# A change to a kernel

A Trainium2 kernel in raw Bass. Each change is traced through the code before it is run; then its result is given, and at the end why.

## The inputs

From the reference program:

~~~python
D_MODEL = 2048
BATCH = 1
SEQ = 256
DEPTH = 1
N_MEM = 256
MLA_HEADS = 16
QK_NOPE_DIM = 128
QK_ROPE_DIM = 64
V_HEAD_DIM = 128
KV_LORA_RANK = 512
QK_HEAD_DIM = QK_NOPE_DIM + QK_ROPE_DIM
SOFTMAX_SCALE = QK_HEAD_DIM ** -0.5
ROPE_THETA = 10000.0
Q_BLOCK = 128
LRU_WIDTH = D_MODEL
LRU_BLOCKS = 16
LRU_BLOCK_DIM = LRU_WIDTH // LRU_BLOCKS
LRU_CONV_WIDTH = 4
LRU_C = 8.0
X_HEADS = 4
X_HEAD_DIM = 128
D_FF = 5632
FFN_CONV_WIDTH = 3
EPS = 1e-6
Q_COLS = MLA_HEADS * QK_HEAD_DIM
IN_SIZES = (Q_COLS, KV_LORA_RANK, QK_ROPE_DIM, LRU_WIDTH, LRU_WIDTH, D_MODEL, D_MODEL)
IN_COLS = sum(IN_SIZES)
IN_SPLIT_IDX = tuple(int(v) for v in np.cumsum(IN_SIZES)[:-1])
kernel_name = "hybrid_mla_rglru_gated_merge_layer"
~~~

The reference program's inputs, by name, type and shape:

~~~text
x: float32 [1, 256, 2048]
mem: float32 [1, 256, 2048]
positions: int32 [1, 256]
g_pre_mix: float32 [1, 2048]
g_post_mix: float32 [1, 2048]
w_in: float32 [1, 2048, 11840]
g_ckv: float32 [1, 512]
w_ukv: float32 [1, 512, 4096]
w_o_mla: float32 [1, 2048, 2048]
w_conv_lru: float32 [1, 4, 2048]
b_conv_lru: float32 [1, 2048]
w_rg: float32 [1, 16, 128, 128]
b_rg: float32 [1, 16, 128]
w_ig: float32 [1, 16, 128, 128]
b_ig: float32 [1, 16, 128]
lru_lambda: float32 [1, 2048]
w_o_lru: float32 [1, 2048, 2048]
w_out: float32 [1, 2048, 2048]
g_pre_x: float32 [1, 2048]
g_post_x: float32 [1, 2048]
g_mem: float32 [1, 2048]
w_cq: float32 [1, 2048, 512]
w_ck: float32 [1, 2048, 512]
w_cv: float32 [1, 2048, 512]
w_co: float32 [1, 512, 2048]
g_pre_ffn: float32 [1, 2048]
g_post_ffn: float32 [1, 2048]
w_up: float32 [1, 2048, 11264]
w_fconv: float32 [1, 3, 11264]
b_fconv: float32 [1, 11264]
w_down: float32 [1, 5632, 2048]
~~~

## The kernel

This version passes the check below. Parts that the changes do not touch are left out, as marked.

~~~python
from contextlib import ExitStack
import concourse.bass as bass
from concourse import mybir
F32 = mybir.dt.float32
F32R = mybir.dt.float32r
I32 = mybir.dt.int32
ALU = mybir.AluOpType
ACT = mybir.ActivationFunctionType
AX = mybir.AxisListType.X
P = 128
D = 2048
T = 256
KT = D // P
HEADS, NOPE, ROPE = 16, 128, 64
# ... lines 15 to 22 left out
SLOTS = 4
LEAD = 2
OFF_CKV = HEADS * QH
OFF_LX = OFF_CKV + RANK + ROPE
OFF_LY = OFF_LX + D
OFF_GM = OFF_LY + D
OFF_GL = OFF_GM + D
# ... lines 30 to 38 left out
TERMS = [(0, 0), (1, 0), (0, 1)]
XSCALE = 128 ** -0.5
Q_ORDER = [1, 2, 0]
NEG = -1e30
G_PRE_MIX, G_POST_MIX, G_PRE_X, G_POST_X, G_MEM, G_PRE_FFN, G_POST_FFN, B_CONV = range(0, 128, 16)
W_CONV, B_RG, B_IG, LAM, G_CKV = 128, 192, 208, 224, 240
W_F, B_F = 256, 640
class Phase:
    def __init__(self, after, trips, ends):
        self.trips, self.ends, self.n = trips, ends, len(ends)
        self.p0 = after.p_end if after else 0
        self.t0 = after.t_end if after else 0
        self.g0 = after.g_end if after else 0
        self.used, self.done, g = [], [], 0
        for e in ends:
            self.done += [g + j + 1 for j in range(e)]
            g += max(e, 1)
            self.used.append(g)
        self.steps, self.tiles = g, sum(ends)
        self.p_end = self.p0 + self.n * trips
        self.t_end = self.t0 + self.tiles * trips
        self.g_end = self.g0 + self.steps * trips
        assert self.n % SLOTS == 0
    def p(self, i, c):
        return i * self.n + self.p0 + c
    def t(self, i, j):
        return i * self.tiles + self.t0 + j
    def g(self, i, off):
        return i * self.steps + self.g0 + off
    def landed(self, i, c):
        return i * (16 * self.n // SLOTS) + 16 * ((self.p0 + c) // SLOTS + 1)
class Tally:
    def __init__(self, eng, sem):
        self.eng, self.sem, self.n, self.off = eng, sem, 0, 0
    def mark(self, ins):
        ins.then_inc(self.sem, 1)
        self.n += 1
        return ins
    def now(self):
        return self.off + self.n
    def wait(self):
        self.eng.wait_ge(self.sem, self.now())
    def link(self, ins):
        self.mark(ins)
        self.wait()
PH_A = Phase(None, 1, [0] * 7 + [1])
# ... lines 85 to 94 stand in the diff
PH_CV = Phase(PH_CQ, 1, [0, 2, 0, 2])
PH_CO = Phase(PH_CV, 1, [0] * 4)
PH_UP, PH_DN, _last = [], [], PH_CO
for _first, _count in GROUPS:
    PH_UP.append(Phase(_last, _count // 2, [0, 2, 0, 2]))
# ... lines 100 to 102 left out
def build(nc, a, out):
    def w3(ap):
        return ap.rearrange("(k p) c -> p k c", p=P)
    w_in, w_ukv, w_om, w_ol, w_out = (w3(a[n][0]) for n in ("w_in", "w_ukv", "w_o_mla", "w_o_lru", "w_out"))
# ... lines 107 to 113 left out
    with ExitStack() as ctx:
        def sb(name, shape, dt=F32):
            return ctx.enter_context(nc.sbuf_tensor(name, shape, dt))
        def sem(name):
            return ctx.enter_context(nc.semaphore(name))
        raw = sb("raw", [P, SLOTS, 2048])
        wsp = sb("wsp", [P, SLOTS, 2, 2048], F32R)
        hsp = sb("hsp", [P, KT, 2 * T], F32R)
        asp = sb("asp", [P, KT, 2 * T], F32R)
        big_a = sb("big_a", [P, KT, T])
        big_b = sb("big_b", [P, KT, T])
        scr = sb("scr", [P, 4096])
        cr = sb("cr", [P, 4, T])
# ... lines 127 to 133 left out
        st = sb("st", [P, 96])
        nst = sb("nst", [P, 4, 20])
        ps = ctx.enter_context(nc.psum_tensor("ps", [P, 8, 512], F32))
        def s(c, n=1):
            return scr[:, c * T:(c + n) * T]
        a_tok = big_a[:, :, :].rearrange("p (m k) t -> p m (k t)", m=2)
        b_tok = big_b[:, :, :].rearrange("p (m k) t -> p m (k t)", m=2)
# ... lines 141 to 151 left out
        PT = [scr[:, 2048 + 384 * e:2048 + 384 * e + 384] for e in range(2)]
        QRAW, QROPE, ROTT = s(11), s(12), s(13)
        QN = [s(14), s(15)]
        VC = scr[:, 768:1280].rearrange("p (m e d) -> p m e d", m=2, e=2)
        KC = [cur[:, e * T:(e + 1) * T] for e in range(2)]
# ... lines 157 to 163 stand in the diff
        g_res = scr[:, 4 * T:12 * T]
        junk, junk3 = ([scr[:, n * T:(n + 2) * T] for n in at] for at in ((0, 2), (12, 14)))
# ... lines 166 to 168 left out
        UR, UC = [s(0), s(1), s(4), s(5)], [s(2), s(3), s(6), s(7)]
        HID = [s(12), s(13)]
        landed = [sem(f"landed{n}") for n in range(SLOTS)]
        hi_done, lo_done, gemm_step = sem("hi_done"), sem("lo_done"), sem("gemm_step")
        cross_done, tile_out = sem("cross_done"), sem("tile_out")
        dve_self, pool_self = sem("dve_self"), sem("pool_self")
        x_in = [sem(f"x_in{n}") for n in range(8)]
        par_in, pos_in, gate_w_in, mem_in, x2_in = (
# ... lines 177 to 181 left out
        par_turned, par_ready = sem("par_turned"), sem("par_ready")
        x_sq, x_scaled, x_turned, x_hi, x_lo = (sem(n) for n in ("x_sq", "x_scaled", "x_turned", "x_hi", "x_lo"))
        ckv_mm, ckv_sq, ckv_out, ckv_scaled, ckv_turned, ckv_hi, ckv_lo = (
            sem(n) for n in ("ckv_mm", "ckv_sq", "ckv_out", "ckv_scaled", "ckv_turned", "ckv_hi", "ckv_lo"))
        var_ready, root_ready = sem("var_ready"), sem("root_ready")
        angle_ready, table_ready = sem("angle_ready"), sem("table_ready")
        rot_done, roped = sem("rot_done"), sem("roped")
# ... lines 189 to 200 stand in the diff
        g_mix_in, wo_mm, wo_sq, wo_gain = (sem(n) for n in ("g_mix_in", "wo_mm", "wo_sq", "wo_gain"))
        x2_out, x2_sq, x2_scale, x2_turned, x2_hi, x2_lo = (
            sem(n) for n in ("x2_out", "x2_sq", "x2_scale", "x2_turned", "x2_hi", "x2_lo"))
        g_x_in, co_mm, co_sq, co_gain, diag_made = (sem(n) for n in ("g_x_in", "co_mm", "co_sq", "co_gain", "diag_made"))
        x3_turned, x3_hi, x3_lo, x3_out, x3_sq, rr_mm = (
            sem(n) for n in ("x3_turned", "x3_hi", "x3_lo", "x3_out", "x3_sq", "rr_mm"))
# ... lines 207 to 222 left out
        def quarter(b):
            return slice(b * 512, (b + 1) * 512)
# ... lines 225 to 227 left out
        def load_rows(eng, rows):
            eng.wait_ge(prow_zero, 1)
            for tile, at, name in rows:
                src = a[name]
# ... lines 232 to 235 left out
                if name == "w_conv_lru":
                    src = src[0].rearrange("k (r c) -> (k r) c", c=P)
                elif name in ("b_rg", "b_ig"):
                    src = src[0]
                else:
                    src = src[0].rearrange("(r c) -> r c", c=P)
                n = src.shape[0]
                eng.dma_start(PROW[at:at + n, tile, :], src).then_inc(par_in, 16)
        def xst(h, n):
            at = 64 + 8 * h + 2 * n
            return st[:, at:at + 2]
        def col(base, m):
# ... lines 248 to 255 left out
        def rounds(eng, ph, body, first_apart=False, last_apart=False):
            first, n = int(first_apart), ph.trips - last_apart
            if first_apart:
                body(0)
            if n - first == 1:
                body(first)
            else:
                with eng.Fori(first, n) as i:
                    body(i)
            if last_apart:
                body(ph.trips - 1)
        @block.sync
        def _(sp):
            def piece(ph, i, c, k, cols, src):
                if not isinstance(i, int) or ph.p(i, c) >= SLOTS:
                    sp.wait_ge(lo_done, ph.p(i, c) - SLOTS + 1)
                slot = (ph.p0 + c) % SLOTS
                dst = raw[:, slot, 0:k * cols].rearrange("p (k c) -> p k c", k=k)
                sp.dma_start(dst, src).then_inc(landed[slot], 16)
            def wide(ph, i, c, w, col):
                h = KT // 2
                piece(ph, i, c, h, T, w[:, (c % 2) * h:(c % 2) * h + h, bass.ds(col, T)])
            def plain(ph, w, base=0):
                def body(i):
                    for c in range(4):
                        wide(ph, i, c, w, i * 512 + base + (c // 2) * T)
                rounds(sp, ph, body)
            def q_cols(ph, unit0):
                def body(i):
                    for c in range(4):
                        piece(ph, i, c, 4, 2 * QH, w_in[:, 4 * c:4 * c + 4, bass.ds(i * (2 * QH) + unit0 * 2 * QH, 2 * QH)])
# ... lines 287 to 299 left out
            sp.dma_start(invf[:, :], a["inv_freq"]).then_inc(pos_in, 16)
# ... lines 301 to 303 left out
            def ukv(i):
                for c in range(4):
# ... lines 306 to 323 stand in the diff
                piece(PH_WO, p // 4, p % 4, 2, 1024, w_out[:, k:k + 2, c0:c0 + 1024])
            plain(PH_CK, w_ck)
            plain(PH_CQ, w_cq)
            plain(PH_CV, w_cv)
            for c in range(4):
                piece(PH_CO, 0, c, 1, D, w_co[:, c:c + 1, :])
# ... lines 330 to 340 left out
            for m in range(2):
                for b in range(4):
                    sp.wait_ge(fin_out, 4 * m + b + 1)
                    cols = slice(b * 512, (b + 1) * 512)
# ... lines 345 to 347 left out
        def _(pe):
            last_in = {}
            def enter(ph, banks):
                need = max([last_in[b] + 1 for n, b in enumerate(banks)
                            if b in last_in and last_in[b] > ph.t0 + n - len(banks)] or [0])
                if need:
                    pe.wait_ge(tile_out, need)
                for n, b in enumerate(banks):
                    last_in[b] = ph.t_end - len(banks) + n
            def claim(ph, i, j, back=4):
                if not isinstance(i, int) or ph.t(i, j) >= back:
                    pe.wait_ge(tile_out, ph.t(i, j) + 1 - back)
            def arrive(ph, i, c):
                pe.wait_ge(lo_done, ph.p(i, c) + 1)
# ... lines 362 to 387 left out
            def wide_piece(ph, i, c, src, ready=None, paced=False):
                u, h = c // 2, c % 2
                arrive(ph, i, c)
                order = [(j, k) for k in range(8) for j in range(2)] if paced else [(j, k) for j in range(2) for k in range(8)]
                for j, k in order:
                    if k == 0 and h == 0:
                        claim(ph, i, 2 * u + j)
                    if ready and j == 0:
                        ready(8 * h + k)
                    f, l = h == 0 and k == 0, h == 1 and k == 7
                    feature_tile(ph, i, c, 2 * u + j, 2 * u + j, c, lambda part, _, k=k, j=j: wtile(c, part, 8, k, j * P),
                                 8 * h + k, 1, src, f, l, l or (h == 0 and j == 1 and k == 7))
            def wide_unit(ph, i, u, src, between=None, ready=None):
                for c in (2 * u, 2 * u + 1):
# ... lines 402 to 413 stand in the diff
                    pe.matmul(ps[:, 7, 0:P], ident[:, :], ident[:, :], start=True, stop=True)
            warm(11)
            pe.wait_ge(g_in0, 16)
            pe.transpose(ps[:, 4, 0:P], GROW, ident[:, :]).then_inc(g_turned, 1)
            def turn(src_tok, k, bank, col, done):
                for m in range(2):
                    mm = pe.transpose(ps[:, bank, col + m * P:col + (m + 1) * P], src_tok[:, m, k * P:(k + 1) * P], ident[:, :])
                mm.then_inc(done, 1)
# ... lines 422 to 496 left out
            def attention(u, between):
# ... lines 498 to 531 left out
                mm.then_inc(pv_done, 1)
            pe.wait_ge(tile_out, PH_Q0.t_end)
# ... lines 534 to 550 stand in the diff
                    if c != 2:
                        return
                    pe.wait_ge(gate_w_in, i * 32 + 32)
                    for e in range(2):
                        pe.wait_ge(conv_done, i * 2 + e + 1)
                        if not isinstance(i, int) or i:
                            pe.wait_ge(gates_act, i * 4)
                        for g in range(2):
                            mm = pe.matmul(ps[:, 4 + e, g * T:(g + 1) * T], GW[:, g, e, :], XC[e], start=True, stop=True)
                        mm.then_inc(gates_mm, 1)
                wide_unit(PH_LRU, i, 0, hsp)
# ... lines 562 to 602 stand in the diff
                    if k % 4 == 0:
                        pe.wait_ge(x2_out, k // 2 + 2)
# ... lines 605 to 748 left out
        def _(act):
            load_x(act, 1)
            def root(n, out_, in_, scale=1.0):
                act.wait_ge(var_ready, n)
                act.activation(out_, in_, ACT.Sqrt, scale=scale).then_inc(root_ready, 1)
            def hi(ph, i, c):
                p0 = ph.p0 + c
                if isinstance(i, int) and ph.p(i, c) >= PIECES:
                    return
                if c >= SLOTS and c - SLOTS < ph.n:
                    act.wait_ge(gemm_step, ph.g(i, ph.used[c - SLOTS]))
                elif not isinstance(i, int) or ph.g(i, 0) > 0:
                    act.wait_ge(gemm_step, ph.g(i, 0))
                act.wait_ge(landed[p0 % SLOTS], ph.landed(i, c))
                n = piece_size(ph, c)
                act.activation(wsp[:, p0 % SLOTS, 0, 0:n], raw[:, p0 % SLOTS, 0:n], ACT.Copy).then_inc(hi_done, 1)
            def cross(ph, i, j, slot=None, bank=None, scaled=None):
                slot = j % 4 if slot is None else slot
                bank = j % 4 if bank is None else bank
                act.wait_ge(gemm_step, ph.g(i, ph.done[j]))
                if not isinstance(i, int) or ph.t(i, j) >= 3:
                    act.wait_ge(tile_out, ph.t(i, j) - 2)
# ... lines 771 to 784 stand in the diff
                for m in range(2):
                    act.wait_ge(x_in[4 * m + b], 16)
                    act.activation(b_tok[:, m, quarter(b)], a_tok[:, m, quarter(b)], ACT.Square,
                                   accum_out=nst[:, 3, 4 * m + b:4 * m + b + 1]).then_inc(x_sq, 1)
# ... lines 789 to 837 left out
            def attention(u, ph, i, between):
# ... lines 839 to 843 left out
                for e in range(2):
                    act.wait_ge(neg_max, u * 2 + e + 1)
                    for q in range(2):
                        n = 2 * e + q
                        blk = PR[e][:, P * q:P * q + P * (q + 1)]
                        act.activation(blk, blk, ACT.Exp, bias=st[:, 12 + n:13 + n],
                                       accum_out=st[:, 16 + n:17 + n]).then_inc(exps_done, 1)
# ... lines 851 to 858 left out
                act.activation(asp[:, bass.ds(u * 2, 2), 0:T], ps[:, 6, :].rearrange("p (e t) -> p e t", e=2),
                               ACT.Copy).then_inc(o_hi, 1)
            def q_tiles(i, part):
                if part:
# ... lines 863 to 891 stand in the diff
                    act.activation(YY[e], YY[e], ACT.Gelu_apprx_tanh).then_inc(y_act, 1)
            def y_hi(i):
                for e in range(2):
                    act.wait_ge(hrg, i * 2 + e + 1)
                    act.activation(asp[:, bass.ds(i * 2 + e, 1), 0:T].rearrange("p a t -> p (a t)"), YY[e],
                                   ACT.Copy).then_inc(hrg_hi, 1)
            def lru(i):
# ... lines 899 to 919 left out
                if not isinstance(i, int) or i < ph.trips - 1:
                    for g, w in enumerate((w_rg, w_ig)):
                        act.dma_start(GW[:, g, :, :], w[:, bass.ds(i * 2 + 2, 2), :]).then_inc(gate_w_in, 16)
                hi(ph, i, 5)
                for e in range(2):
# ... lines 925 to 953 stand in the diff
                    act.activation(asp[:, k, 0:T], ps[:, 4 + (k // 2) % 4, (k % 2) * T:(k % 2 + 1) * T], ACT.Copy,
                                   scale=par[:, G_MEM + k:G_MEM + k + 1]).then_inc(mem_hi, 1)
            def square(out_, in_, norm, m, b):
                return act.activation(out_, in_, ACT.Square, accum_out=nst[:, norm, 4 * m + b:4 * m + b + 1])
# ... lines 958 to 964 left out
            def root2(n, norm, ms):
                root(n, nst[:, norm, 10 + ms.start:10 + ms.stop], nst[:, norm, 8 + ms.start:8 + ms.stop])
# ... lines 967 to 977 stand in the diff
            def x2_high(ks):
                for k in ks:
                    act.wait_ge(x2_turned, k - k % 2 + 2)
                    act.activation(hsp[:, k, 0:T], ps[:, 4 + (k // 2) % 4, (k % 2) * T:(k % 2 + 1) * T], ACT.Copy,
# ... lines 982 to 1115 left out
            for m in range(2):
                for b in range(4):
                    act.wait_ge(y_out, 8 * (len(GROUPS) - 1) + 4 * m + b + 1)
                    act.activation(sq_junk[:, b * 512:(b + 1) * 512], y_tok[:, m, b * 512:(b + 1) * 512], ACT.Square,
                                   accum_out=st[:, 40 + 4 * m + b:41 + 4 * m + b]).then_inc(fin_sq, 1)
                root(9 + m, st[:, 4 + m:5 + m], st[:, 2 + m:3 + m])
        @block.vector
        def _(dve):
            own = Tally(dve, dve_self)
            def lo(ph, i, c):
                p0 = ph.p0 + c
                if isinstance(i, int) and ph.p(i, c) >= PIECES:
                    return
                dve.wait_ge(hi_done, ph.p(i, c) + 1)
                n, slot = piece_size(ph, c), p0 % SLOTS
                dve.tensor_tensor(wsp[:, slot, 1, 0:n], raw[:, slot, 0:n], wsp[:, slot, 0, 0:n].bitcast(F32),
                                  ALU.subtract).then_inc(lo_done, 1)
            def add(ph, i, j, dst, slot=None, bank=None):
                slot = j % 4 if slot is None else slot
                bank = j % 4 if bank is None else bank
                dve.wait_ge(cross_done, ph.t(i, j) + 1)
                return dve.tensor_tensor(dst, ps[:, bank, 0:T], cr[:, slot, :], ALU.add)
            def tile_at(buf, m):
                return buf[:, bass.ds(m, 1), :].rearrange("p a t -> p (a t)")
            def small_rms(n, src_sem, count):
                dve.wait_ge(src_sem, count)
                dve.tensor_scalar(st[:, 2:4], st[:, 0:2], 1.0 / D, EPS, ALU.mult, ALU.add).then_inc(var_ready, 1)
                dve.wait_ge(root_ready, n)
                newton(st[:, 2:4], st[:, 4:6], st[:, 6:8], st[:, 26:28])
            def newton(v, root_, r0, r):
# ... lines 1146 to 1149 left out
                ins = dve.tensor_tensor(r, r, r0, ALU.mult)
# ... lines 1151 to 1198 left out
            for to in (0, 64):
                ins = dve.tensor_tensor(KRAW[to:to + 64, :], ps[64:P, 4, 0:T], cr[64:P, 3, :], ALU.add)
# ... lines 1201 to 1224 left out
            def rotate(n, dst, src):
# ... lines 1226 to 1228 left out
                dve.tensor_tensor(dst, dst, ROTT, ALU.add).then_inc(roped, 1)
            lo(PH_Q0, 0, 4)
            lo(PH_Q0, 0, 5)
            def q_out(ph, i):
                low, high = slice(0, 64), slice(64, P)
                moves = {1: [(low, QRAW, low), (high, QN[1], low)],
                         2: [(low, QN[1], high), (high, QRAW, high)]}
                for n, b in enumerate(Q_ORDER):
                    dve.wait_ge(cross_done, ph.t(i, n) + 1)
                    if b == 0:
                        ins = dve.tensor_tensor(QN[0], ps[:, b, 0:T], cr[:, n, :], ALU.add)
                    else:
                        for src, dst, to in moves[b]:
                            ins = dve.tensor_tensor(dst[to, :], ps[src, b, 0:T], cr[src, n, :], ALU.add)
                    ins.then_inc(tile_out, 1)
# ... lines 1244 to 1265 left out
            def attention(u, ph, i, between, per=0):
# ... lines 1267 to 1286 left out
                dve.tensor_tensor(asp[:, bass.ds(u * 2, 2), T:2 * T], ps[:, 6, :].rearrange("p (e t) -> p e t", e=2),
                                  asp[:, bass.ds(u * 2, 2), 0:T].bitcast(F32), ALU.subtract).then_inc(o_lo, 1)
            n0 = own.n
            dve.wait_ge(mask_made, 2)
# ... lines 1291 to 1323 stand in the diff
                own.n, own.off = n0, i * 8
                lo(ph, i, 2)
                lo(ph, i, 3)
                for e in range(2):
                    add(ph, i, e, XR[e]).then_inc(tile_out, 1)
# ... lines 1329 to 1332 left out
                for d in (1, 2, 3):
                    for e in range(2):
                        dve.wait_ge(dve_self, own.now() - 1 + (e if d == 3 else 0))
                        ins = dve.scalar_tensor_tensor(out=XC[e][:, d:T], in0=XR[e][:, 0:T - d],
# ... lines 1337 to 1358 left out
            def y_lo(i):
                for e in range(2):
                    dve.wait_ge(hrg_hi, i * 2 + e + 1)
                    m = asp[:, bass.ds(i * 2 + e, 1), :].rearrange("p a t -> p (a t)")
# ... lines 1363 to 1388 stand in the diff
                    dve.scalar_tensor_tensor(out=asp[:, k, T:2 * T], in0=ps[:, 4 + (k // 2) % 4, (k % 2) * T:(k % 2 + 1) * T],
                                             scalar=par[:, G_MEM + k:G_MEM + k + 1], in1=asp[:, k, 0:T].bitcast(F32),
                                             op0=ALU.mult, op1=ALU.subtract).then_inc(mem_lo, 1)
            def wo_gains(ns):
                for n in ns:
                    dve.wait_ge(wo_sq, n + 1)
                    m, cols = wo_cols(n)
                    dve.tensor_tensor(b_tok[:, m, cols], ps[:, n, :], g_res[:, cols], ALU.mult).then_inc(wo_gain, 1)
            def make_diag(norm, m):
                dve.tensor_scalar(diag[m], ident[:, :], nst[:, norm, 14 + m:15 + m], None, ALU.mult).then_inc(diag_made, 1)
# ... lines 1399 to 1406 stand in the diff
                    dve.wait_ge(mem_turned, KT)
                    wo_gains(range(4))
# ... lines 1409 to 1626 left out
        def _(pool):
# ... lines 1628 to 1639 left out
            def attention(u):
                if not isinstance(u, int):
                    pool.wait_ge(pv_done, u)
                pool.tensor_copy(cur[:, :].rearrange("p (e t) -> p e t", e=2), big_a[:, bass.ds(u * 2, 2), :]).then_inc(kv_cur, 1)
                pool.tensor_copy(scr[:, 768:1280].rearrange("p (m d) -> p m d", m=2), b_tok[:, :, bass.ds(u * T, T)]).then_inc(kv_cur, 1)
                for e in range(2):
                    pool.wait_ge(sums_inv, u * 2 + e + 1)
                    for q in range(2):
                        n = 2 * e + q
                        blk = PR[e][:, P * q:P * q + P * (q + 1)]
                        inv = st[:, 20 + n:21 + n].to_broadcast([P, P * (q + 1)])
                        pool.tensor_tensor(blk, blk, inv, ALU.mult).then_inc(probs_ready, 1)
# ... lines 1652 to 1655 left out
            n0 = own.n
# ... lines 1657 to 1661 left out
            def lru(i):
# ... lines 1663 to 1665 left out
                for e in range(2):
# ... lines 1667 to 1670 left out
                    own.mark(pool.tensor_tensor(SQT[e], SQT[e], RC[e], ALU.mult))
                    own.link(pool.tensor_scalar(RC[e], RC[e], 2.0, -1.0, ALU.mult, ALU.add))
                    pool.tensor_tensor(SQT[e], SQT[e], IG[e], ALU.mult).then_inc(lru_a, 1)
                assert own.n == n0 + 6
# ... lines 1675 to 1691 stand in the diff
                        done = i * 2 + f0 + e
                        pool.wait_ge(gelu_done, done + 1)
                        pool.wait_ge(up_conv, i * 4 + 2 * f0 + 2 + e + 1)
                        if not isinstance(i, int) or f0:
# ... lines 1696 to 1716 left out
~~~

## The check

Each version is built for the chip and then run in the instruction-level simulator with its race detector on. The run must end, and the outputs must be finite and agree with the reference within bounds. A version can fail by a data race, a semaphore race, a deadlock, NaN or inf, wrong values, a read of memory that it has not written, or a refusal by the build. The simulator fills memory that was never written with NaN and refuses most reads of bytes that still belong to an earlier tile.

## Change 1, to the kernel above

~~~diff
--- before.py
+++ after.py
@@ -85,10 +85,10 @@
 PH_Q0 = Phase(PH_A, 1, [0, 0, 0, 3])
 PH_UKV = Phase(PH_Q0, 2, [4] * 4)
 PH_Q = Phase(PH_UKV, HEADS // 2 - 1, [0, 0, 0, 3])
-PH_GM = Phase(PH_Q, 4, [0, 2, 0, 2])
-PH_OM = Phase(PH_GM, 4, [0, 2, 0, 2])
+PH_GM = Phase(PH_Q, 2, [0, 0, 0, 2] * 2)
+PH_OM = Phase(PH_GM, 2, [0, 0, 0, 2] * 2)
 PH_LRU = Phase(PH_OM, 8, [0, 2, 0, 2])
-PH_OL = Phase(PH_LRU, 8, [0, 2, 0, 2])
+PH_OL = Phase(PH_LRU, 4, [0, 0, 0, 2] * 2)
 PH_WO = Phase(PH_OL, 4, [0] * 4)
 PH_CK = Phase(PH_WO, 1, [0, 2, 0, 2])
 PH_CQ = Phase(PH_CK, 1, [0, 2, 0, 2])
@@ -157,7 +157,7 @@
         GW = cur[:, :].rearrange("p (g e j) -> p g e j", g=2, e=2)
         XR, XC, RG, IG = ([s(n), s(n + 1)] for n in (0, 2, 4, 6))
         TH, SQT, RC, YY = ([s(n), s(n + 1)] for n in (8, 10, 12, 14))
-        OL_O, OL_G = [s(0), s(1)], [s(2), s(3)]
+        OLG = [s(0, 2), s(2, 2)]
         CVT = scr[:, 0:4 * T].rearrange("p (m d) -> p m d", m=2)
         CKT = [s(12 + j) for j in range(4)]
         RR = s(11)
@@ -189,12 +189,11 @@
         scores_done, neg_max, exps_done, sums_inv, probs_ready, probs_turned, probs_copied, pv_done, o_hi, o_lo = (
             sem(n) for n in ("scores_done", "neg_max", "exps_done", "sums_inv", "probs_ready", "probs_turned",
                              "probs_copied", "pv_done", "o_hi", "o_lo"))
-        gate_done = sem("gate_done")
         conv_done, gates_mm, gates_act, lru_t, lru_root, lru_a, lru_scan, y_act, hrg, hrg_hi, hrg_lo = (
             sem(n) for n in ("conv_done", "gates_mm", "gates_act", "lru_t", "lru_root", "lru_a", "lru_scan",
                              "y_act", "hrg", "hrg_hi", "hrg_lo"))
         lru_rc = sem("lru_rc")
-        olg_sig, merged_out, m_hi, m_lo = sem("olg_sig"), sem("merged_out"), sem("m_hi"), sem("m_lo")
+        merged_out, m_turned, m_hi, m_lo = sem("merged_out"), sem("m_turned"), sem("m_hi"), sem("m_lo")
         mem_sq, mem_scaled, mem_turned, mem_hi, mem_lo = (
             sem(n) for n in ("mem_sq", "mem_scaled", "mem_turned", "mem_hi", "mem_lo"))
         rms_ready = sem("rms_ready")
@@ -306,18 +305,24 @@
                     piece(PH_UKV, i, c, RT, 512, w_ukv[:, :, bass.ds(i * 2048 + c * 512, 512)])
             rounds(sp, PH_UKV, ukv)
             q_cols(PH_Q, 1)
-            plain(PH_GM, w_in, OFF_GM)
-            plain(PH_OM, w_om)
+            def quarter_rows(ph, i, c, w, col):
+                piece(ph, i, c, 4, 512, w[:, 4 * (c % 4):4 * (c % 4) + 4, bass.ds(col, 512)])
+            def tokens(ph, w, base=0):
+                for i in range(ph.trips):
+                    for c in range(8):
+                        quarter_rows(ph, i, c, w, i * 1024 + base + (c // 4) * 512)
+            tokens(PH_GM, w_in, OFF_GM)
+            tokens(PH_OM, w_om)
             def lru(i):
                 for c in range(4):
                     wide(PH_LRU, i, c, w_in, i * T + (OFF_LX if c < 2 else OFF_LY))
             rounds(sp, PH_LRU, lru)
             def o_lru(i):
-                for c in range(4):
-                    if c < 2:
-                        wide(PH_OL, i, c, w_in, i * T + OFF_GL)
+                for c in range(8):
+                    if c < 4:
+                        quarter_rows(PH_OL, i, c, w_in, i * 512 + OFF_GL)
                     else:
-                        wide(PH_OL, i, c, w_ol, i * 2 * P)
+                        quarter_rows(PH_OL, i, c, w_ol, i * 512)
             rounds(sp, PH_OL, o_lru)
             for p in range(16):
                 k, c0 = 2 * (p % 8), (p // 8) * 1024
@@ -402,12 +407,22 @@
                     wide_piece(ph, i, c, src, ready, paced=ready is not None)
                     if between:
                         between(c)
-            def plain(ph, src):
-                enter(ph, [0, 1, 2, 3])
-                def body(i):
-                    for u in range(2):
-                        wide_unit(ph, i, u, src)
-                rounds(pe, ph, body)
+            def rows_mm(bank, src, k, m, c, cols, first, last):
+                for t, (part, low) in enumerate(TERMS):
+                    mm = pe.matmul(ps[:, bank, :], src[:, k, low * T + m * P:low * T + (m + 1) * P], wsp[:, c, part, cols],
+                                   start=(first and t == 0), stop=(last and t == 2))
+                return mm
+            def token_piece(ph, i, c, src, banks, back=4):
+                q, j0 = c % 4, 2 * (c // 4)
+                arrive(ph, i, c)
+                for m in range(2):
+                    if q == 0:
+                        claim(ph, i, j0 + m, back)
+                    for k in range(4):
+                        mm = rows_mm(banks[j0 % 4 + m], src, 4 * q + k, m, q, slice(k * 512, (k + 1) * 512),
+                                     q == 0 and k == 0, q == 3 and k == 3)
+                    if q == 3 or m == 1:
+                        mm.then_inc(gemm_step, 1)
             pe.wait_ge(consts_made, 2)
             def warm(count):
                 for _ in range(count):
@@ -534,17 +549,20 @@
             for n, b in enumerate(Q_ORDER):
                 last_in[b] = PH_Q.t_end - 3 + n
             rounds(pe, PH_Q, lambda i: attention(i, lambda c: q_piece(PH_Q, i, c)), first_apart=True)
-            enter(PH_GM, [0, 1, 2, 3])
-            def scores_read(k):
-                if k == 7:
-                    pe.wait_ge(neg_max, HEADS)
-            attention(HEADS // 2 - 1,
-                      lambda c: wide_piece(PH_GM, 0, c, hsp, ready=scores_read if c == 2 else None))
-            with pe.Fori(1, PH_GM.trips) as i:
-                for c in range(4):
-                    wide_piece(PH_GM, i, c, hsp)
+            gm_banks = [1, 2, 0, 3]
+            attention(HEADS // 2 - 1, lambda c: token_piece(PH_GM, 0, c, hsp, gm_banks, back=3))
+            pe.wait_ge(neg_max, HEADS)
+            for c in range(4, 8):
+                token_piece(PH_GM, 0, c, hsp, gm_banks, back=3)
+            for c in range(8):
+                token_piece(PH_GM, 1, c, hsp, gm_banks)
+            for n, b in enumerate(gm_banks):
+                last_in[b] = PH_GM.t_end - 4 + n
             pe.wait_ge(o_lo, HEADS // 2)
-            plain(PH_OM, asp)
+            enter(PH_OM, [0, 1, 2, 3])
+            for i in range(PH_OM.trips):
+                for c in range(8):
+                    token_piece(PH_OM, i, c, asp, [0, 1, 2, 3])
             enter(PH_LRU, [0, 1, 2, 3])
             def lru(i):
                 def gates(c):
@@ -562,41 +580,54 @@
                 wide_unit(PH_LRU, i, 1, hsp, between=gates)
             rounds(pe, PH_LRU, lru, first_apart=True)
             enter(PH_OL, [0, 1, 2, 3])
+            def turn_merged(ks):
+                for k in ks:
+                    if k % 4 == 0:
+                        pe.wait_ge(merged_out, 2 * (k // 4) + 2)
+                    if k >= 8 and k % 2 == 0:
+                        pe.wait_ge(m_lo, k - 6)
+                    turn(a_tok, k, 4 + k // 2 % 4, (k % 2) * T, m_turned)
             def o_lru(i):
-                wide_unit(PH_OL, i, 0, hsp)
-                pe.wait_ge(hrg_lo, KT)
-                wide_unit(PH_OL, i, 1, asp)
-            rounds(pe, PH_OL, o_lru)
-            def rows_mm(bank, src, k, m, c, cols, first, last):
-                for t, (part, low) in enumerate(TERMS):
-                    mm = pe.matmul(ps[:, bank, :], src[:, k, low * T + m * P:low * T + (m + 1) * P], wsp[:, c, part, cols],
-                                   start=(first and t == 0), stop=(last and t == 2))
-                return mm
+                last = isinstance(i, int) and i == PH_OL.trips - 1
+                for c in range(8):
+                    if c == 4:
+                        pe.wait_ge(hrg_lo, KT)
+                    token_piece(PH_OL, i, c, hsp if c < 4 else asp, [0, 1, 2, 3])
+                    if last and c == 3:
+                        pe.wait_ge(gates_act, 2 * KT)
+                        turn_merged(range(8))
+                    if last and c == 5:
+                        turn_merged(range(8, 12))
+            rounds(pe, PH_OL, o_lru, first_apart=True, last_apart=True)
             def turn_mem(ks):
                 for k in ks:
+                    if k == 0:
+                        pe.wait_ge(m_lo, KT)
                     if k >= 8 and k % 2 == 0:
                         pe.wait_ge(mem_lo, k - 6)
                     turn(b_tok, k, 4 + k // 2 % 4, (k % 2) * T, mem_turned)
             for p in range(16):
                 arrive(PH_WO, p // 4, p % 4)
                 if p < 8:
-                    pe.wait_ge(m_lo, p + 1)
+                    pe.wait_ge(m_lo, 2 * p + 2)
                 if p == 8:
                     pe.wait_ge(mem_lo, KT)
-                for k in (2 * (p % 8), 2 * (p % 8) + 1):
-                    for m in range(2):
-                        if p == 0 and k == 0:
-                            pe.wait_ge(tile_out, PH_OL.t_end - 2 + 2 * m)
-                        for b in range(2):
-                            at = (k % 2) * 1024 + b * 512
-                            mm = rows_mm(4 * (p // 8) + 2 * m + b, hsp, k, m, p % 4, slice(at, at + 512), k == 0, k == KT - 1)
-                            if k == KT - 1 and (m, b) != (1, 1):
-                                mm.then_inc(wo_mm, 1)
+                pair = (2 * (p % 8), 2 * (p % 8) + 1)
+                for m, k in [(m, k) for m in range(2) for k in pair] if p == 0 else [(m, k) for k in pair for m in range(2)]:
+                    if p == 0 and k == 0:
+                        pe.wait_ge(tile_out, PH_OL.t_end - 2 + 2 * m)
+                    for b in range(2):
+                        at = (k % 2) * 1024 + b * 512
+                        mm = rows_mm(4 * (p // 8) + 2 * m + b, hsp, k, m, p % 4, slice(at, at + 512), k == 0, k == KT - 1)
+                        if k == KT - 1 and (m, b) != (1, 1):
+                            mm.then_inc(wo_mm, 1)
                 mm.then_inc(gemm_step, 1)
                 if p == 0:
+                    turn_merged(range(12, KT))
+                if p == 2:
                     pe.wait_ge(mem_scaled, 2)
                     turn_mem(range(8))
-                if p == 3:
+                if p == 5:
                     turn_mem(range(8, KT))
             def turn_x2(c):
                 for k in X2_TURNS[c]:
@@ -771,14 +802,10 @@
                 if scaled is not None:
                     act.wait_ge(up_ready, scaled)
                 act.activation(cr[:, slot, :], ps[:, bank, T:2 * T], ACT.Copy).then_inc(cross_done, 1)
-            def plain(ph):
-                def body(i):
-                    for c in range(4):
-                        hi(ph, i, c + LEAD)
-                        if c % 2:
-                            for e in range(2):
-                                cross(ph, i, c - 1 + e)
-                rounds(act, ph, body)
+            def gate(ph, i, j, bank, dst):
+                act.wait_ge(gemm_step, ph.g(i, ph.done[j]))
+                act.wait_ge(tile_out, ph.t(i, j))
+                act.activation(dst, ps[:, bank, :], ACT.Sigmoid).then_inc(tile_out, 1)
             act.wait_ge(consts_made, 1)
             act.activation(st[:, 95:96], ones[:, 0:1], ACT.Sqrt)
             for b in range(4):
@@ -863,29 +890,30 @@
                     for n, b in enumerate(Q_ORDER):
                         cross(PH_Q, i, n, slot=n, bank=b)
             rounds(act, PH_Q, lambda i: attention(i, PH_Q, i, lambda part: q_tiles(i, part)))
-            def gm_tiles(i, part):
-                for e in range(2):
-                    cross(PH_GM, i, 2 * part + e)
-                for e in range(2):
-                    act.wait_ge(tile_out, PH_GM.t(i, 2 * part + e + 1))
-                    m = big_a[:, bass.ds(i * 4 + 2 * part + e, 1), :].rearrange("p a t -> p (a t)")
-                    act.activation(m, m, ACT.Sigmoid).then_inc(gate_done, 1)
-            attention(HEADS // 2 - 1, PH_GM, 0, lambda part: gm_tiles(0, part))
+            def gm_gates(i, half):
+                for m in range(2):
+                    gate(PH_GM, i, 2 * half + m, [1, 2, 0, 3][2 * half + m], a_tok[:, m, quarter(2 * i + half)])
+            attention(HEADS // 2 - 1, PH_GM, 0, lambda part: part and gm_gates(0, 0))
             for m in range(2):
                 act.dma_start(b_tok[:, m, :], mem_tok[:, m, :]).then_inc(mem_in, 16)
             for g, w in enumerate((w_rg, w_ig)):
                 act.dma_start(GW[:, g, :, :], w[:, 0:2, :]).then_inc(gate_w_in, 16)
-            with act.Fori(1, PH_GM.trips) as i:
-                for part in range(2):
-                    hi(PH_GM, i, 2 * part + 2)
-                    hi(PH_GM, i, 2 * part + 3)
-                    gm_tiles(i, part)
-            act.wait_ge(mem_in, 32)
-            for m in range(2):
-                act.activation(scr[:, 2048:4096], b_tok[:, m, :], ACT.Square, accum_out=st[:, m:m + 1]).then_inc(mem_sq, 1)
-                act.wait_ge(mem_sq, m + 1)
-            root(3, st[:, 4:6], st[:, 2:4])
-            plain(PH_OM)
+            for c in range(4, 8):
+                hi(PH_GM, 0, c + LEAD)
+            gm_gates(0, 1)
+            for c in range(8):
+                hi(PH_GM, 1, c + LEAD)
+                if c % 4 == 3:
+                    gm_gates(1, c // 4)
+            for i in range(PH_OM.trips):
+                for c in range(8):
+                    hi(PH_OM, i, c + LEAD)
+                    if i == 0 and c < 2:
+                        act.wait_ge(mem_in, 32)
+                        act.activation(scr[:, 2048:4096], b_tok[:, c, :], ACT.Square, accum_out=st[:, c:c + 1]).then_inc(mem_sq, 1)
+                        act.wait_ge(mem_sq, c + 1)
+                    if i == 0 and c == 2:
+                        root(3, st[:, 4:6], st[:, 2:4])
             def y_gelu(i):
                 for e in range(2):
                     act.wait_ge(tile_out, PH_LRU.t(i, 0) + 3 + e)
@@ -925,29 +953,27 @@
                     cross(ph, i, 2 + e)
             rounds(act, PH_LRU, lru, first_apart=True, last_apart=True)
             y_gelu(PH_LRU.trips - 1)
-            def merged_hi(pairs):
-                for k in pairs:
-                    act.wait_ge(gemm_step, PH_OL.g(PH_OL.trips - 1, PH_OL.used[1]))
-                    act.wait_ge(merged_out, 2 * k + 2)
-                    act.activation(hsp[:, 2 * k:2 * k + 2, 0:T], big_a[:, 2 * k:2 * k + 2, :], ACT.Copy).then_inc(m_hi, 1)
+            def merged_hi(ks):
+                for k in ks:
+                    act.wait_ge(m_turned, k - k % 2 + 2)
+                    act.activation(hsp[:, k, 0:T], ps[:, 4 + k // 2 % 4, (k % 2) * T:(k % 2 + 1) * T], ACT.Copy).then_inc(m_hi, 1)
             def o_lru(i):
                 first, last = (isinstance(i, int) and i == n for n in (0, PH_OL.trips - 1))
-                for c in range(4):
+                for c in range(8):
                     hi(PH_OL, i, c + LEAD)
                     if first and c == 0:
                         y_hi(PH_LRU.trips - 1)
                         act.dma_start(g_res, a["g_post_mix"].to_broadcast([P, D])).then_inc(g_mix_in, 16)
-                    if last and c >= 2:
-                        merged_hi(range(4) if c == 2 else range(4, 7))
-                    if c % 2:
-                        for e in range(2):
-                            cross(PH_OL, i, c - 1 + e)
-                    if c == 1:
-                        for e in range(2):
-                            act.wait_ge(tile_out, PH_OL.t(i, e) + 1)
-                            act.activation(OL_G[e], OL_G[e], ACT.Sigmoid).then_inc(olg_sig, 1)
+                    if c == 3:
+                        if not first:
+                            act.wait_ge(merged_out, i * 2)
+                        for m in range(2):
+                            gate(PH_OL, i, m, m, OLG[m])
+                    if last and c == 4:
+                        merged_hi(range(8))
+                    if last and c == 6:
+                        merged_hi(range(8, 12))
             rounds(act, PH_OL, o_lru, first_apart=True, last_apart=True)
-            merged_hi([7])
             def mem_high(ks):
                 for k in ks:
                     act.wait_ge(mem_turned, k - k % 2 + 2)
@@ -967,11 +993,13 @@
             for p in range(16):
                 hi(PH_WO, p // 4, p % 4 + LEAD)
                 if p == 1:
+                    merged_hi(range(12, KT))
+                if p == 3:
                     mem_high(range(8))
+                if p == 6:
+                    mem_high(range(8, KT))
                 if p == 4:
-                    mem_high(range(8, KT))
-                if p == 5:
-                    act.wait_ge(m_lo, KT // 2)
+                    act.wait_ge(m_lo, KT)
                     act.dma_start(a_tok, x_tok).then_inc(x2_in, 16)
                 if p == 8:
                     wo_square(range(4))
@@ -1291,33 +1319,28 @@
             rounds(dve, PH_Q, lambda i: attention(i, PH_Q, i, lambda part: part and q_out(PH_Q, i), 8))
             assert own.n == n0 + 8
             own.n, own.off = n0 + 8 * PH_Q.trips, 0
-            def gm_tiles(i, part):
-                for e in range(2):
-                    add(PH_GM, i, 2 * part + e, tile_at(big_a, i * 4 + 2 * part + e)).then_inc(tile_out, 1)
-            attention(HEADS // 2 - 1, PH_GM, 0, lambda part: gm_tiles(0, part))
-            with dve.Fori(1, PH_GM.trips) as i:
-                for part in range(2):
-                    lo(PH_GM, i, 2 * part + 2)
-                    lo(PH_GM, i, 2 * part + 3)
-                    gm_tiles(i, part)
-            small_rms(3, mem_sq, 2)
-            for m in range(2):
-                dve.tensor_scalar(b_tok[:, m, :], b_tok[:, m, :], st[:, 26 + m:27 + m], None, ALU.mult).then_inc(mem_scaled, 1)
-            dve.wait_ge(gate_done, KT)
-            n0 = own.n
-            def om(i):
-                own.n, own.off = n0, i * 4
-                for c in range(4):
+            attention(HEADS // 2 - 1, PH_GM, 0, lambda part: None)
+            for c in range(4, 8):
+                lo(PH_GM, 0, c + LEAD)
+            for c in range(8):
+                lo(PH_GM, 1, c + LEAD)
+            def gated(i, half):
+                for m in range(2):
+                    j = 2 * half + m
+                    dve.wait_ge(gemm_step, PH_OM.g(i, PH_OM.done[j]))
+                    dve.wait_ge(tile_out, PH_OM.t(i, j))
+                    g = a_tok[:, m, quarter(2 * i + half)]
+                    dve.tensor_tensor(g, g, ps[:, j, :], ALU.mult).then_inc(tile_out, 1)
+            for i in range(PH_OM.trips):
+                for c in range(8):
                     lo(PH_OM, i, c + LEAD)
-                    if c % 2:
-                        for e in range(2):
-                            own.mark(add(PH_OM, i, c - 1 + e, cr[:, c - 1 + e, :]))
-                        for e in range(2):
-                            dve.wait_ge(dve_self, own.now() - 1 + e)
-                            g = tile_at(big_a, i * 4 + c - 1 + e)
-                            dve.tensor_tensor(g, g, cr[:, c - 1 + e, :], ALU.mult).then_inc(tile_out, 1)
-            rounds(dve, PH_OM, om)
-            own.n, own.off = n0 + 4 * PH_OM.trips, 0
+                    if i == 0 and c == 2:
+                        small_rms(3, mem_sq, 2)
+                    if i == 0 and c in (4, 5):
+                        m = c - 4
+                        dve.tensor_scalar(b_tok[:, m, :], b_tok[:, m, :], st[:, 26 + m:27 + m], None, ALU.mult).then_inc(mem_scaled, 1)
+                    if c % 4 == 3:
+                        gated(i, c // 4)
             n0 = own.n
             def lru(i):
                 ph = PH_LRU
@@ -1363,26 +1386,30 @@
                     dve.tensor_tensor(m[:, T:2 * T], YY[e], m[:, 0:T].bitcast(F32), ALU.subtract).then_inc(hrg_lo, 1)
             rounds(dve, PH_LRU, lru, first_apart=True)
             own.n, own.off = n0 + 8 * PH_LRU.trips, 0
-            def merged_lo(pairs):
-                for k in pairs:
-                    dve.wait_ge(m_hi, k + 1)
-                    dve.tensor_tensor(hsp[:, 2 * k:2 * k + 2, T:2 * T], big_a[:, 2 * k:2 * k + 2, :],
-                                      hsp[:, 2 * k:2 * k + 2, 0:T].bitcast(F32), ALU.subtract).then_inc(m_lo, 1)
+            def merged_lo(ks):
+                for k in ks:
+                    dve.wait_ge(m_hi, k - k % 2 + 2)
+                    dve.tensor_tensor(hsp[:, k, T:2 * T], ps[:, 4 + k // 2 % 4, (k % 2) * T:(k % 2 + 1) * T],
+                                      hsp[:, k, 0:T].bitcast(F32), ALU.subtract).then_inc(m_lo, 1)
             def o_lru(i):
                 first, last = (isinstance(i, int) and i == n for n in (0, PH_OL.trips - 1))
-                for c in range(4):
+                for c in range(8):
                     lo(PH_OL, i, c + LEAD)
                     if first and c == 0:
                         y_lo(PH_LRU.trips - 1)
-                    if last and c >= 2:
-                        merged_lo(range(4) if c == 2 else range(4, 7))
-                    if c % 2:
-                        if not first:
-                            dve.wait_ge(merged_out, i * 2)
-                        for e in range(2):
-                            add(PH_OL, i, c - 1 + e, (OL_G if c == 1 else OL_O)[e]).then_inc(tile_out, 1)
+                    if last and c == 4:
+                        merged_lo(range(8))
+                    if last and c == 6:
+                        merged_lo(range(8, 12))
+                for m in range(2):
+                    dve.wait_ge(gemm_step, PH_OL.g(i, PH_OL.done[2 + m]))
+                    dve.wait_ge(tile_out, PH_OL.t(i, 2 + m))
+                    dve.tensor_tensor(OLG[m], OLG[m], ps[:, 2 + m, :], ALU.mult).then_inc(tile_out, 1)
+                for m in range(2):
+                    dve.wait_ge(tile_out, PH_OL.t(i, 2 + m) + 1)
+                    g = a_tok[:, m, bass.ds(i * 512, 512)]
+                    dve.tensor_tensor(g, g, OLG[m], ALU.add).then_inc(merged_out, 1)
             rounds(dve, PH_OL, o_lru, first_apart=True, last_apart=True)
-            merged_lo([7])
             def mem_low(ks):
                 for k in ks:
                     dve.wait_ge(mem_hi, k - k % 2 + 2)
@@ -1399,8 +1426,10 @@
             for p in range(16):
                 lo(PH_WO, p // 4, p % 4 + LEAD)
                 if p == 1:
+                    merged_lo(range(12, KT))
+                if p == 3:
                     mem_low(range(8))
-                if p == 4:
+                if p == 6:
                     mem_low(range(8, KT))
                 if p == 8:
                     dve.wait_ge(g_mix_in, 16)
@@ -1675,17 +1704,6 @@
             rounds(pool, PH_LRU, lru, first_apart=True)
             y_mult(PH_LRU.trips - 1)
             own.n, own.off = n0 + 6 * PH_LRU.trips, 0
-            n1 = own.n
-            def o_lru(i):
-                own.n, own.off = n1, i * 2
-                for e in range(2):
-                    pool.wait_ge(olg_sig, i * 2 + e + 1)
-                    pool.wait_ge(tile_out, PH_OL.t(i, 2 + e) + 1)
-                    own.link(pool.tensor_tensor(OL_O[e], OL_O[e], OL_G[e], ALU.mult))
-                    g = big_a[:, bass.ds(i * 2 + e, 1), :].rearrange("p a t -> p (a t)")
-                    pool.tensor_tensor(g, g, OL_O[e], ALU.add).then_inc(merged_out, 1)
-            rounds(pool, PH_OL, o_lru)
-            own.n, own.off = n1 + 2 * PH_OL.trips, 0
             for (f0, fn), up in zip(GROUPS, PH_UP):
                 def up_round(i):
                     for e in range(2):
~~~

### Trace

1. Hunks in order.
- Phases: PH_GM and PH_OM become 2 trips of 8 pieces, PH_OL becomes 4 trips of 8, each with ends `[0,0,0,2]*2`.
- Buffers: `OLG` replaces `OL_O` and `OL_G`, in s(0..3).
- Semaphores: `gate_done` and `olg_sig` go, `m_turned` comes.
- SP: weight pieces become 4 k-rows × 512 columns.
- PE: `rows_mm` moves up. `token_piece` drives banks 0-3. `turn_merged` uses banks 4-7. WO order and waits change.
- ACT: `gate` reads a bank into `a_tok` or `OLG`. Memory squares move into OM. `merged_hi` reads PSUM.
- DVE: `gated`, the OL multiply and add, and `merged_lo` from PSUM.
- Pool: its `o_lru` is removed.

2. Phase arithmetic. The ends give used = [1,2,3,5,6,7,8,10], done = [4,5,9,10], steps 10, tiles 4. `token_piece` increments `gemm_step` once for q=0,1,2 and twice for q=3, so 10 per trip, with m=0 at 4 and m=1 at 5. Pieces: GM 16 before and after, OM 16, OL 32. Slots are `c % 4`, since every n is a multiple of 4. A piece holds 4·512 = 2048 elements, as 8·256 did. `piece_size` is not printed.

3. Is a weight slot overwritten early? `hi(ph,i,c)` for c=4..9 waits used[c-4]: c=9 waits used[5]=7, exactly the step of piece 5, which held that slot. For c=2,3 it waits g(i,0), all earlier work. `raw` is held by `lo_done`. Closed.

4. Layout. GM trip i, half h loads columns i·1024+h·512 and the gate writes `quarter(2*i+half)`: the same columns. The stationary is `src[:, k, low*T+m*P...]`, so the output is tokens × 512 columns, one full bank. OL loads i·512 and adds into `a_tok[:, m, ds(i*512,512)]`. TERMS gives hi·hi, lo·hi and hi·lo as before.

5. GM inside attention 7. Banks are [1,2,0,3]; the last Q tiles sat in 1,2,0 at t0-3..t0-1. Claim with back=3: j=0 waits t0-2, j=1 t0-1, j=2 t0, j=3 t0+1. Each covers its bank's last Q tile, and bank 3's older tile is under `pe.wait_ge(tile_out, PH_Q0.t_end)`. Do scores share bank 3? The attention body is left out; `pe.wait_ge(neg_max, HEADS)` now stands before the first write to banks 0 and 3, while banks 1 and 2 carry Q tiles beside attention in every earlier unit.

6. Does a gate overwrite K data still needed? Gates (0,0) write quarter 0 of `a_tok`, big_a rows 0,1,8,9. Pool's unit 7 copy reads rows 14,15, which only gate (1,1) writes, after attention has ended. Closed by the row numbers and by the `gemm_step` wait in `gate`.

7. `tile_out` now has two incrementers. ACT's `gate` waits `tile_out >= t(i,j)` before making it t+1. DVE waits t(i,2+m) before its own increment. In OL trip 0 the first gate waits for all LRU tiles; trip 1 waits for both DVE tiles of trip 0. Every increment follows the previous value, so no wait can be met by a different order.

8. OM. PE `enter` finds bank 3's last tile at t_end-1 and waits for all GM tiles. DVE `gated` waits done[j] and t(i,j); the gate values in `a_tok` precede that count. Memory norm: ACT squares at c=0,1 after `mem_in`. The junk at scr 2048:4096 follows `hi(PH_OM,0,2)`, which waits for all GM steps and so for the attention matmuls ahead of them on PE. DVE waits mem_sq 2, raises `var_ready`; ACT's `root(3)` follows hi(4), which needs only PE piece 0. PE piece 0 needs GM gates and `o_lo`, both already issued. No cycle. The Newton tally stays plain Python counting with off 0, and `n0` is taken afterwards.

9. OL data hazards. OLG[0] and OLG[1] lie on XR and XC. ACT writes them first at c=3 of trip 0, after `y_hi(7)` waited for both last `hrg`, which come after the scans and so after every read of XC. Later trips wait `merged_out >= 2i`, both adds of the previous trip. DVE's product waits for both gates through t(i,2), and the add waits t(i,2+m)+1, its own completed multiply. This matters because the Trainium skill's VectorE page says that DRAIN does not make a same-engine read-after-write safe. `g_res` starts at 4T, past OLG's end.

10. Merged transposes. At c=3 of trip 3, PE waits gates_act 32 = 8 trips·4, freeing banks 4 and 5. k=0..7 needs merged_out 4, from trips 0 and 1. k=8..11 needs 6, and m_lo 2 and 4 for banks 4 and 5. k=12..15 needs 8, and m_lo 6 and 8 for banks 6 and 7. ACT waits for both turns of a bank (m_turned k+2 for even k); DVE waits m_hi for both. Thus no two engines meet in one bank, the collision the Trainium skill's PSUM page warns of.

11. Is `hsp` overwritten while the gate GEMM reads it? The last `hsp` read of OL is piece 3 of trip 3; transposes come after it on PE. The Trainium skill's TensorE page states that matmuls start and complete in program order, and ACT waits `m_turned`. Closed.

12. Deadlock trace of trip 3. PE's turns at c=3 come after its gate increments, so ACT can gate. ACT at c=4 does hi(6) (used[2]=3) and then merged_hi; DVE likewise. PE after c=5 needs merged_out 6, from trip 2, and m_lo up to 4. ACT at c=6 waits used[4]=6, PE piece 4. DVE's final multiply comes after lo(9). Each awaited action is earlier.

13. WO. p=0 for m=0 waits t_end-2, freeing banks 0 and 1; m=1 waits t_end, freeing 2 and 3. Piece p waits m_lo 2p+2. Turns 12..15 follow p=0, ACT and DVE serve them at p=1, before p=6 needs 14. turn_mem waits m_lo 16 before bank 4 is reused. ACT's mem_high at p=3 and p=6 comes after PE's turns at p=2 and p=5. hi(WO,1,2) at p=4 needs pieces 0..3, whose splits are ready. The x2 DMA into `a_tok` waits m_lo 16, behind every transpose read.

14. Removed Pool block: its tally returns to n0+6·8, matching the increments made, and the merge work now sits on DVE. Operands: one PSUM input per VectorE instruction, no PSUM on Pool, 512 fp32 per matmul. Leftover uses of deleted names in unprinted lines cannot be checked.

15. The riskiest access is ACT's and DVE's shared use of banks 4-7 for merged transposes, closed by `act.wait_ge(m_turned, k - k % 2 + 2)`, `dve.wait_ge(m_hi, k - k % 2 + 2)` and `pe.wait_ge(m_lo, k - 6)`. No fault was found in the printed lines; the forecast is a pass, with residual risk in the hidden attention banks and `piece_size`.

Verdict before the run: it passes the check (chance of passing: 83 in 100).

### Result

The version deadlocked.

~~~text
DeadlockException: Deadlock detected!
simulate(): machine quiescent with 62 timeline(s) still parked — deadlock:
  core 0 I-10710: parked on SemWait { wait: SyncWait { sync_type: semaphore, id: 165, ant_name: Some("gates_act"), wait_mode: sem_ge_imm, wait_value: Some(2), wait_reg: None }, receive_overhead_ns: 35 }
  core 0 I-10904: parked on SemWait { wait: SyncWait { sync_type: semaphore, id: 105, ant_name: Some("lo_done"), wait_mode: sem_ge_reg, wait_value: None, wait_reg: Some("SP_tmp_250") }, receive_overhead_ns: 0 }
  core 0 I-2481: parked on SemWait { wait: SyncWait { sync_type: semaphore, id: 163, ant_name: Some("conv_done"), wait_mode: sem_ge_imm, wait_value: Some(1), wait_reg: None }, receive_overhead_ns: 29 }
[cut]
~~~

## Trying a fix

The printed part of the message, which is cut, shows waits for `conv_done` 1, `gates_act` 2 and, with a register count, `lo_done`. The first is PE's in trip 0 of the LRU phase. DVE must pass `add` before convolving, and `add` waits `cross_done` for `ph.t(i, j) + 1`. `t` counts every tile, but `cross_done` rises only in `cross`. Change 1 replaced the GM calls by `gate` and dropped those of `plain(PH_OM)`: 16 tiles raise nothing, so `PH_LRU.t0 + 1` is out of reach. OL skips another 16 before CK. A repair that keeps the tile count must supply both sixteens before the next `add`. Since left-out lines likely wait by tile number too, the count is kept, two per gate, all on ACT. Sharing it with DVE would leave OM increments unordered against early LRU ones.

~~~diff
--- before.py
+++ after.py
@@ -806,5 +806,7 @@
                 act.wait_ge(gemm_step, ph.g(i, ph.done[j]))
                 act.wait_ge(tile_out, ph.t(i, j))
-                act.activation(dst, ps[:, bank, :], ACT.Sigmoid).then_inc(tile_out, 1)
+                for cols in (slice(0, P), slice(P, 2 * P)):
+                    act.activation(dst[:, cols], ps[:, bank, cols], ACT.Sigmoid).then_inc(cross_done, 1)
+                act.activation(dst[:, T:2 * T], ps[:, bank, T:2 * T], ACT.Sigmoid).then_inc(tile_out, 1)
             act.wait_ge(consts_made, 1)
             act.activation(st[:, 95:96], ones[:, 0:1], ACT.Sqrt)
~~~

Eight GM gates give 16 `cross_done` increments for the 16 GM and OM tiles; eight OL gates do the same for OL. The three pieces cover all 512 columns, and `tile_out` still rises once, on the last. The new risk is that consumers rely on ACT finishing its pieces in order, as `q_out` relies on DVE. A greater risk is a race or left-out dependency after the LRU phase that the deadlock hid. Chance of passing: 77 in 100.

The patched version passed the check.

The run confirms that `cross_done` keeps up with the tile index again; it was not made on a chip. The patch cures the fault and adds no wait. It gives up the single whole-bank activation in `gate`, and its `cross_done` increments stand for crosses that never ran. A count of real crosses, used in `add` and in any left-out wait on `cross_done` that takes its number from the tile index, would also serve; the try kept the tile count on a guess about those left-out waits.

## Why change 1 failed

The rule comes from the code: a wait's number must count increments that exist. Before the change every `PH_GM`, `PH_OM` and `PH_OL` tile passed through `cross`, so `cross_done` matched `ph.t`. After it, 57 crosses precede LRU while `t0` is 73. A chip would hang too: the Trainium skill's page on debugging hangs lists unsatisfiable semaphore waits as a cause.

The trace in hindsight. Step 7 noted that `tile_out` "now has two incrementers" and counted that semaphore only. It did not ask which semaphore the removed `cross(PH_GM, ...)`, `plain(PH_OM)` and `cross(PH_OL, ...)` calls used to raise. No step visited the first LRU `add`. Step 12 traced deadlock only in trip 3 of OL, past the point where the run stops.

Step 8 also misread `enter`: for `PH_OM` the test is strict, so bank 3 (last tile t_end-1 of GM) gives no need. Bank 0 does, and the wait is t_end-1, not all GM tiles. Bank 3 is protected by `claim` for tile 3, which waits `PH_OM.t0`. Step 5 likewise gave the wrong guard for bank 3's older tile: `PH_Q0.t_end` is 4 and covers no `PH_UKV` tile, whereas the claim of GM tile 3, at t0+1, covers every tile before `PH_GM`. Neither misreading is the fault, and the patched version leaves those lines as they were.

To carry over. When a change moves tiles from one handoff semaphore to another but keeps a shared tile index, recount the abandoned semaphore at each later wait that takes its number from that index, unchanged phases included.
